# A change to a kernel

A Trainium2 kernel in Tile for eight cores. Each change is traced through the code before it is run; then its result is given, and at the end why.

## The inputs

From the reference program:

~~~python
D_MODEL = 1024
BATCH = 1
SEQ = 512
DEPTH = 1
N_HEADS = 16
N_KV_HEADS = 2
GROUP = N_HEADS // N_KV_HEADS
HEAD_DIM = 64
WINDOW = 128
BLOCK = 128
ATTN_SCALE = 1.0 / math.sqrt(HEAD_DIM)
NEG_INF = -1e30
POOL_WINDOWS = (2, 4, 8, 16)
N_POOL_GROUPS = len(POOL_WINDOWS)
POOL_GROUP = 128
POOL_W = N_POOL_GROUPS * POOL_GROUP
Q_W = N_HEADS * HEAD_DIM
KV_W = N_KV_HEADS * HEAD_DIM
IN_W = Q_W + 2 * KV_W + POOL_W + 2 * D_MODEL
SPLITS = (Q_W, Q_W + KV_W, Q_W + 2 * KV_W, Q_W + 2 * KV_W + POOL_W, Q_W + 2 * KV_W + POOL_W + D_MODEL)
PEER_HEADS = 8
N_KEYS = 128
N_EXPERTS = N_KEYS * N_KEYS
D_KEY = 256
D_HALF = D_KEY // 2
PEER_TOPK = 16
PEER_CHUNK = 128
EPS = 1e-5
kernel_name = 'hybrid_swa_pool_peer_block'
_drawn_inputs = setup_float32
def setup_float32(seed: int = 0) -> dict:
    key = jax.random.key(0)
    ks = jax.random.split(key, 16)
    f32 = jnp.float32
    L = DEPTH
    nrm = lambda k, shape, std: jax.random.normal(k, shape, f32) * std
    return {
        'x': jax.random.normal(ks[0], (BATCH, SEQ, D_MODEL), f32),
        'ln_mix_g': 1.0 + nrm(ks[1], (L, D_MODEL), 0.05),
        'w_in': nrm(ks[2], (L, D_MODEL, IN_W), D_MODEL ** -0.5),
        'b_in': nrm(ks[3], (L, IN_W), 0.02),
        'attn_sinks': nrm(ks[4], (L, N_HEADS), 0.5),
        'w_attn_up': nrm(ks[5], (L, Q_W, D_MODEL), Q_W ** -0.5),
        'w_pool_grp': nrm(ks[6], (L, N_POOL_GROUPS, POOL_GROUP, POOL_GROUP), POOL_GROUP ** -0.5),
        'pool_scale': 1.0 + nrm(ks[7], (L, POOL_W), 0.1),
        'w_pool_up': nrm(ks[8], (L, POOL_W, D_MODEL), POOL_W ** -0.5),
        'w_o': nrm(ks[9], (L, D_MODEL, D_MODEL), D_MODEL ** -0.5),
        'ln_ffn_g': 1.0 + nrm(ks[10], (L, D_MODEL), 0.05),
        'w_query': nrm(ks[11], (L, D_MODEL, PEER_HEADS * D_KEY), D_MODEL ** -0.5),
        'sub_keys': nrm(ks[12], (L, PEER_HEADS, 2, N_KEYS, D_HALF), D_HALF ** -0.5),
        'u_experts': nrm(ks[13], (L, N_EXPERTS, D_MODEL), D_MODEL ** -0.5),
        'v_experts': nrm(ks[14], (L, N_EXPERTS, D_MODEL), PEER_HEADS ** -0.5),
        'ln_final_g': 1.0 + nrm(ks[15], (D_MODEL,), 0.05),
    }
def setup_float32(seed=0):
    import zlib
    import numpy as np
    out = dict(_drawn_inputs(seed))
    spreads = {}
    factors = {'b_in': 2.749, 'attn_sinks': 8.0}
    for name, (base, spread) in spreads.items():
        noise = np.random.default_rng([zlib.crc32(name.encode()), seed]).standard_normal(out[name].shape)
        drawn = base * np.exp(spread * noise) if base else spread * noise
        out[name] = __import__('jax').numpy.asarray(drawn.astype(out[name].dtype))
    for name, factor in factors.items():
        out[name] = (out[name] * factor).astype(out[name].dtype)
    return out
def setup_inputs():
    return {k: jnp.asarray(v).astype(jnp.bfloat16) for k, v in setup_float32(0).items()}
~~~

## The kernel

This version passes the check below. Parts that the changes do not touch are left out, as marked.

~~~python
import math
import concourse.bass as bass
from concourse import mybir
BF = mybir.dt.bfloat16
F32 = mybir.dt.float32
I32 = mybir.dt.int32
F32R = mybir.dt.float32r
OP = mybir.AluOpType
AF = mybir.ActivationFunctionType
AX = mybir.AxisListType
G8 = [list(range(8))]
MESH = ("core_a", "core_b", "hbm")
NEG = -1.0e30
def input_shard_spec():
    return {
        "w_query": (None, None, MESH),
        "sub_keys": (None, MESH, None, None, None),
        "u_experts": (None, MESH, None),
        "v_experts": (None, MESH, None),
    }
def kernel(tc, ins, outs):
    nc = tc.nc
    out = outs[0]
    V, A, P, T, S = nc.vector, nc.scalar, nc.gpsimd, nc.tensor, nc.sync
    x = ins["x"][0]
    w_in = ins["w_in"][0]
    b_in = ins["b_in"]
    w_up = ins["w_attn_up"][0]
    w_grp = ins["w_pool_grp"][0]
    w_pup = ins["w_pool_up"][0]
    w_o = ins["w_o"][0]
    w_q = ins["w_query"][0]
    sub_keys = ins["sub_keys"][0]
    u_e = ins["u_experts"][0]
    v_e = ins["v_experts"][0]
    NOSYNC = mybir.DependencyInfo(mybir.DependencyClass.NoSync, mybir.DependencyReason.DATA)
    SYNC = mybir.DependencyInfo(mybir.DependencyClass.Sync, mybir.DependencyReason.DATA)
    def a2a(dst, src, pattern, stream, **kw):
        with tc.collective(replica_groups=G8, shared_outs=[dst], sems=1, stream=stream) as cc:
            (recv,) = cc.sems
            inc = cc.remote_dma_broadcast_einops(dst, src, remote_sem=recv, **{kw.pop("kind", "rearrange"): pattern}, **kw)
            cc.wait_inc(recv, inc, acquire=[dst])
    def dcol(k):
        return slice(256 * (k // 2) + k % 2, 256 * (k // 2) + 256, 2)
    class Pair:
        def __init__(self, dsts, stream):
            self.cm = tc.collective(replica_groups=G8, shared_outs=list(dsts), sems=len(dsts), stream=stream)
            self.k = len(dsts)
            self.cc = self.cm.__enter__()
            self.n = 0
        def send(self, dst, src, pattern, kind="rearrange"):
            sem = self.cc.sems[self.n]
            self.n += 1
            inc = self.cc.remote_dma_broadcast_einops(dst, src, remote_sem=sem, **{kind: pattern})
            self.cc.wait_inc(sem, inc, acquire=[dst])
            if self.n == self.k:
                self.cm.__exit__(None, None, None)
    pid_s = S.partition_id()
    pid_v = V.partition_id()
    with tc.sbuf_pool(name="c", bufs=1) as C:
        hN = C.tile([64, 4, 2, 128], F32, name="hN")
        hR = C.tile([128, 2, 64, 4], F32, name="hR")
        gfin = C.tile([64, 256], F32, name="gfin")
        uT = C.tile([128, 16, 8, 128], BF, name="uT")
        skT = C.tile([128, 2, 128], BF, name="skT")
        xcut = ((0, 2), (2, 4), (4, 8))
        xall = [C.tile([128, 8, b - a, 64], BF, name=f"xall{a}") for a, b in xcut]
        F_cm = tc.sbuf_pool(name="f", bufs=1)
        F = F_cm.__enter__()
        rG = F.tile([128, 128], BF, name="rG")
        nc.vector.memset(rG[:], 0.0)
        rA = F.tile([32, 128], BF, name="rA")
        rB = F.tile([4, 384], BF, name="rB")
        A.dma_start(out=rG[0:8, :], in_=ins["ln_mix_g"][0].rearrange("(k p) -> k p", p=128))
        xt = F.tile([128, 4, 1024], BF, name="xt")
        for t in range(4):
            S.dma_start(out=xt[:, t, :], in_=x[t * 128:(t + 1) * 128, :])
        wkv = F.tile([128, 8, 128], BF, name="wkv")
        wqz = F.tile([128, 8, 128], BF, name="wqz")
        wpz = F.tile([128, 8, 64], BF, name="wpz")
        wgt = F.tile([128, 8, 256], BF, name="wgt")
        kvh = pid_s // 4
        segs = [
            (wkv[:, :, 0:64], kvh * 64 + 1024, 64),
            (wkv[:, :, 64:128], kvh * 64 + 1152, 64),
            (wqz[:], pid_s * 128, 128),
            (wpz[:], pid_s * 64 + 1280, 64),
            (wgt[:], pid_s * 256 + 1792, 256),
        ]
        w_in3 = w_in.rearrange("(k p) n -> p k n", p=128)
        brow = uT[0:1, 11].rearrange("o k t -> o (k t)")
        gf4 = F.tile([4, 256], BF, name="gf4")
        for n_, (o, src, n) in enumerate(segs):
            S.dma_start(out=o, in_=w_in3[:, :, bass.ds(src, n)])
            if n_ == 1:
                S.dma_start(out=rA[0:30, :], in_=b_in[0].rearrange("(k p) -> k p", p=128))
                S.dma_start(out=rA[30:32, :].rearrange("h (s d) -> h s d", s=2), in_=b_in[0, 1024:1280].rearrange("(s h d) -> h s d", s=2, h=2))
                S.dma_start(out=brow[0:1, 512:528], in_=ins["attn_sinks"][0:1, :])
            if n_ == 2:
                S.dma_start(out=brow[0:1, 0:256].rearrange("o (a b) -> o a b", a=4), in_=b_in[0:1, bass.ds(pid_s * 64 + 1280, 64)].unsqueeze(1).to_broadcast([1, 4, 64]))
            if n_ == 3:
                S.dma_start(out=rB[:, 256:384], in_=ins["pool_scale"][0].rearrange("(k p) -> k p", p=128))
                S.dma_start(out=rB[:, 0:256], in_=ins["ln_ffn_g"][0].rearrange("(k p) -> k p", p=256))
        wg = F.tile([64, 128], BF, name="wg")
        S.dma_start(out=wg[:], in_=w_grp.rearrange("o p n -> (o p) n")[bass.ds(pid_s * 64, 64), :])
        wau = F.tile([128, 8, 1024], BF, name="wau")
        wau3 = w_up.rearrange("(k p) n -> p k n", p=128)
        for h in range(2):
            S.dma_start(out=wau[:, 4 * h:4 * h + 4, :], in_=wau3[:, 4 * h:4 * h + 4, :])
        wpu = F.tile([128, 4, 1024], BF, name="wpu")
        S.dma_start(out=wpu[:], in_=w_pup.rearrange("(k p) n -> p k n", p=128))
        xo = F.tile([64, 1024], BF, name="xo")
        S.dma_start(out=xo[:], in_=x[bass.ds(pid_s * 64, 64), :])
        wos = [F.tile([128, 8, 256], BF, name=f"wo{h}") for h in range(4)]
        wo3 = w_o.rearrange("(k p) n -> p k n", p=128)
        held0, held1, held2 = [], [], []
        S.dma_start(out=gf4[:], in_=ins["ln_final_g"].rearrange("(q f) -> q f", f=256))
        for h in range(4):
            ld = S.dma_start(out=wos[h][:], in_=wo3[:, :, 256 * h:256 * h + 256])
            if h >= 2:
                (held0 if h == 2 else held1).append(ld)
        u3 = u_e.rearrange("(i p) d -> p i d", p=128)
        uns = []
        def u_load(b):
            un = C.tile([128, 2, 1024], BF, name="uv", bufs=8)
            uns.append(un)
            return S.dma_start(out=un[:], in_=u3[:, 2 * b:2 * b + 2, :])
        sk = F.tile([128, 2, 128], BF, name="sk")
        held1.append(u_load(0))
        wq = C.tile([128, 8, 256], BF, name="wq")
        held1.append(u_load(1))
        held1.append(S.dma_start(out=wq[:].rearrange("p (k a) n -> p k (a n)", a=2), in_=w_q.rearrange("(k p a) n -> p k (a n)", p=128, a=2)))
        held1.append(S.dma_start(out=sk[:], in_=sub_keys[0].rearrange("s k d -> k s d")))
        EN = mybir.EngineType
        with tc.psum_pool(name="pf", bufs=1) as PF:
            ms1 = tc.manual_schedule(engines={EN.PE, EN.DVE, EN.Activation, EN.Pool})
            ms1.__enter__()
            def zt(dtype=F32):
                return PF.tile([128, 512], F32, name="z", tag="z", bufs=4)
            def tt_(shape):
                return PF.tile(shape, BF, name="t", tag="t", bufs=2)
            def smt(shape, dt=F32):
                return PF.tile(shape, dt, name="sm", tag="sm", bufs=1)
            ones_bf = C.tile([128, 128], BF, name="ones_bf")
            P.memset(ones_bf[:], 1.0)
            wide = uT[:, 12, 0:4, :].rearrange("p k t -> p (k t)")
            V.memset(wide, 0.0)
            id_bf = C.tile([128, 128], BF, name="id_bf")
            P.affine_select(id_bf[:], ones_bf[:], [[-1, 128]], OP.is_equal, 0.0, base=0, channel_multiplier=1)
            nhalf = C.tile([128, 1], F32, name="nhalf")
            P.memset(nhalf[:], -0.5)
            def warm(n):
                wps = smt([128, 512])
                for _ in range(n):
                    T.matmul(wps[:], ones_bf[:], wide, start=True, stop=True)
            kT = F.tile([128, 640], BF, name="kT")
            V.memset(kT[:, 0:128], 0.0)
            vk = F.tile([128, 5, 64], BF, name="vk")
            V.memset(vk[:, 0, :], 0.0)
            qT = F.tile([128, 512], BF, name="qT")
            w4 = F.tile([128, 4], F32, name="w4")
            for j, w in enumerate((2, 4, 8, 16)):
                P.memset(w4[:, j:j + 1], float(w))
            dio = F.tile([128, 128], F32, name="dio")
            P.iota(dio[:], [[1, 128]], base=0, channel_multiplier=-1, allow_small_or_imprecise_dtypes=True)
            tio = F.tile([128, 128], F32, name="tio")
            P.iota(tio[:], [[1, 128]], base=1, channel_multiplier=0, allow_small_or_imprecise_dtypes=True)
            pms = F.tile([128, 3, 128], BF, name="pms")
            invs = F.tile([128, 512], F32, name="invs")
            def pool_consts():
                gv = pid_v // 2
                wcol = F.tile([128, 2], F32, name="wcol")
                V.tensor_copy(wcol[:, 0:1], w4[:, bass.ds(gv, 1)])
                V.tensor_scalar(wcol[:, 1:2], wcol[:, 0:1], -128.0, None, OP.add)
                cnt = F.tile([128, 128], F32, name="cnt")
                V.tensor_scalar(cnt[:], tio[:], wcol[:, 0:1], None, OP.min)
                V.tensor_scalar(pms[:, 0, :], dio[:], wcol[:, 1:2], None, OP.is_lt)
                lt = F.tile([128, 128], F32, name="lt")
# ... lines 179 to 182 left out
            def pool_consts2(cnt, wcol):
                dg = F.tile([128, 128], BF, name="dg")
                P.tensor_tensor(dg[:], cnt[:], id_bf[:], OP.mult)
                P.tensor_tensor(pms[:, 2, :], pms[:, 1, :], dg[:], OP.subtract)
                dg2 = F.tile([128, 128], BF, name="dg2")
                P.tensor_tensor(dg2[:], id_bf[:], wcol[:, 0:1].to_broadcast([128, 128]), OP.mult)
                P.tensor_tensor(pms[:, 1, :], pms[:, 1, :], dg2[:], OP.subtract)
                P.tensor_copy(invs[:, 16:512], invs[:, 15:16].to_broadcast([128, 496]))
            xnT = F.tile([128, 8, 512], BF, name="xnT")
            gB = uT[:, 14]
            sel8 = uT[:, 13]
            P.affine_select(sel8, ones_bf[:].unsqueeze(1).to_broadcast([128, 8, 128]), [[-1, 8], [0, 128]], OP.is_equal, 0.0, base=0, channel_multiplier=1)
            xns, rss = {}, {}
            pc = pool_consts()
            warm(5)
            def sq(t):
                ss = F.tile([128, 1], F32, name="ss", bufs=4)
                if True:
                    junk = F.tile([128, 1024], BF, name="junk", tag="junk", bufs=1)
                    A.activation(junk[:], xt[:, t, :], AF.Square, accum_out=ss[:])
                else:
                    V.scalar_tensor_tensor(uT[:, 15].rearrange("p k t -> p (k t)"), xt[:, t, :], 1.0, xt[:, t, :], OP.mult, OP.mult, accum_out=ss[:])
                ms = F.tile([128, 1], F32, name="ms", bufs=4)
                P.tensor_scalar(ms[:], ss[:], 1.0 / 1024, 1e-5, OP.mult, OP.add)
                rss[t] = F.tile([128, 1], F32, name="rs", bufs=4)
                P.tensor_tensor(rss[t][:], ms[:], nhalf[:], OP.pow)
            def xn_(t):
                xns[t] = F.tile([128, 1024], BF, name="xn", tag="xn", bufs=3)
                if t == 3:
                    A.activation(xns[t][:], xt[:, t, :], AF.Copy, scale=rss[t][:])
                else:
                    V.tensor_scalar(xns[t][:], xt[:, t, :], rss[t][:], None, OP.mult)
            def xT_(t):
                tp = tt_([128, 8, 128])
                for k in range(8):
                    T.transpose(tp[:, k, :], xns[t][:, k * 128:(k + 1) * 128], id_bf[:])
                xns[t] = tp
            def ev(t):
                V.tensor_tensor(xnT[:, :, t * 128:(t + 1) * 128], xns[t][:], gB, OP.mult)
            gcols = F.tile([128, 32], BF, name="gcols")
            gcols2 = F.tile([128, 12], BF, name="gcols2")
            cB = F.tile([128, 5], F32, name="cB")
            sink = F.tile([128, 2], F32, name="sink")
            nsink = F.tile([128, 2], F32, name="nsink")
            sink16 = F.tile([128, 16], F32, name="sink16")
            gffn = gcols2[:, 0:8]
            pscf = cB[:, 4:5]
            def cols2():
                gq_ = smt([128, 3, 4], BF)
                for a in range(2):
                    T.transpose(gq_[:, a, :], rB[:, a:256:2], id_bf[0:4, 0:4])
                T.transpose(gq_[:, 2, :], rB[:, 256:384], id_bf[0:4, 0:4])
                V.tensor_copy(gcols2[:, 0:8].rearrange("p (k a) -> p a k", a=2), gq_[:, 0:2, :])
                V.tensor_copy(gcols2[:, 8:12], gq_[:, 2, :])
            def cols():
                gq_ = smt([128, 32], BF)
                T.transpose(gq_[:], rA[:], id_bf[0:32, 0:32])
                V.tensor_copy(gcols[:], gq_[:])
                V.tensor_copy(cB[:, 1:2], gcols[:, bass.ds(pid_v // 4 + 30, 1)])
                V.tensor_copy(cB[:, 0:1], gcols[:, bass.ds(pid_v, 1)])
            def sinks():
                sps = smt([128, 16])
                T.matmul(sps[:], ones_bf[0:1, :], brow[0:1, 512:528], start=True, stop=True)
                V.tensor_copy(sink16[:], sps[:])
                V.tensor_copy(sink[:], sink16[:, bass.ds(pid_v * 2, 2)])
                V.tensor_scalar(nsink[:], sink[:], -1.0, None, OP.mult)
# ... lines 249 to 251 left out
            for j in range(2):
                gp_ = PF.tile([128, 512], F32, name="z", tag="z", bufs=4)
                T.matmul(gp_[:], rG[:], sel8[:, 4 * j:4 * j + 4, :].rearrange("p k n -> p (k n)"), start=True, stop=True)
                gps_.append(gp_)
            def zk_quarter(t):
                for k in range(8):
                    T.matmul(zk0[:, t * 128:(t + 1) * 128], wkv[:, k, :], xnT[:, k, t * 128:(t + 1) * 128], start=(k == 0), stop=(k == 7))
            def gB_ev(j):
                V.tensor_copy(gB[:, 4 * j:4 * j + 4, :].rearrange("p k n -> p (k n)"), gps_[j][:])
# ... lines 261 to 269 left out
            zk0 = PF.tile([128, 512], F32, name="z", tag="z", bufs=4)
# ... lines 271 to 278 left out
            mask = F.tile([128, 256], BF, name="mask")
# ... lines 280 to 282 left out
            mask2 = F.tile([128, 2, 2, 256], BF, name="mask2")
# ... lines 284 to 292 left out
            def zhalf(w, h):
                ps = zt()
                for k in range(8):
                    T.matmul(ps[:, 0:256], w[:, k, :], xnT[:, k, 256 * h:256 * h + 256], start=(k == 0), stop=(k == 7))
                return ps
            vT = F.tile([128, 512], BF, name="vT")
            def kv_ev(h, ps):
                so_ = slice(128 + 256 * h, 384 + 256 * h)
                A.activation(kT[0:64, so_], ps[0:64, 0:256], AF.Identity, bias=cB[0:64, 1:2])
                A.activation(kT[64:128, so_], ps[0:64, 0:256], AF.Identity, bias=cB[0:64, 1:2])
            def v_ev(h, ps):
                V.tensor_scalar(vT[64:128, 256 * h:256 * h + 256], ps[64:128, 0:256], cB[64:128, 1:2], None, OP.add)
            def q_ev1(ps):
                V.tensor_scalar(qT[:, 256:512], ps[:, 0:256], cB[:, 0:1], None, OP.add)
            def q_ev(h, ps):
                A.activation(qT[:, 256 * h:256 * h + 256], ps[:, 0:256], AF.Identity, bias=cB[:, 0:1])
            def v_T(h):
                if h == 0:
                    U["vps"] = smt([128, 4, 64], BF)
                vps = U["vps"]
                for b in (2 * h, 2 * h + 1):
                    T.transpose(vps[:, b, :], vT[64:128, b * 128:(b + 1) * 128], id_bf[64:128, 64:128])
            U = {}
            id2 = F.tile([128, 128], BF, name="id2")
            bh = F.tile([128, 4], F32, name="bh")
            def small_cols():
                cols2()
                V.tensor_copy(cB[:, 2:4], gcols[:, bass.ds(pid_v * 2 + 14, 2)])
                V.tensor_copy(cB[:, 4:5], gcols2[:, bass.ds(pid_v // 2 + 8, 1)])
                V.tensor_scalar(id2[:], id_bf[:], 2.0, None, OP.mult)
                V.tensor_scalar(bh[:], cB[:, 0:4], 0.5, None, OP.mult)
            so = F.tile([128, 8, 2, 64], BF, name="so")
            def a_sc(bp):
                sps = [zt(), zt()]
                for h in range(2):
                    T.matmul(sps[h][:], id_bf[:], mask2[:, bp].rearrange("p b k -> p (b k)"), start=True, stop=False)
                    U[2 * bp + h] = sps[h][:].rearrange("p (b k) -> p b k", b=2)
                for c in range(2):
                    b = 2 * bp + c
                    for h in range(2):
                        r = slice(64 * h, 64 * h + 64)
                        T.matmul(U[2 * bp + h][:, c, :], qT[r, b * 128:(b + 1) * 128], kT[r, b * 128:b * 128 + 256], start=False, stop=(c == 1))
            def a_mx(u):
                h = u % 2
                spv = U[u]
                mx = F.tile([128, 2], F32, name="mx", bufs=2)
                V.tensor_reduce(mx[:], spv, AX.X, OP.max)
                nm = F.tile([128, 2], F32, name="nm", bufs=4)
                V.tensor_scalar(nm[:], mx[:], -0.125, nsink[:, h:h + 1], OP.mult, OP.min)
                U[u] = (spv, nm)
            def a_exp(u):
                h = u % 2
                spv, nm = U[u]
                es = F.tile([128, 2], F32, name="es", bufs=4)
                pr = F.tile([128, 2, 256], BF, name="pr", bufs=4)
                sm = F.tile([128, 2], F32, name="sm", bufs=4)
# ... lines 349 to 351 left out
                st_ = F.tile([128, 2], F32, name="st_", bufs=4)
# ... lines 353 to 355 left out
            def a_rc(u):
                es, pr, st_ = U[u]
                rc = F.tile([128, 2], F32, name="rc", bufs=4)
                V.reciprocal(rc[:], st_[:])
                U[u] = (es, pr, rc)
            def a_nrm(u):
                es, pr, sm = U[u]
                for c in range(2):
                    V.tensor_scalar(pr[:, c, :], pr[:, c, :], sm[:, c:c + 1], None, OP.mult)
            def a_T(u):
                es, pr, sm = U[u]
                pt = tt_([128, 2, 2, 128])
                for c in range(2):
                    for kb in range(2):
                        T.transpose(pt[:, c, kb, :], pr[:, c, kb * 128:(kb + 1) * 128], id_bf[:])
                U[u] = pt
            def a_Tev(u, cp=V.tensor_copy):
                pT = F.tile([128, 2, 2, 128], BF, name="pT", bufs=4)
                cp(pT[:], U[u][:])
                U[u] = pT
            def a_pv(bp):
                for c in range(2):
                    b = 2 * bp + c
                    for kb in range(2):
                        for h in range(2):
                            T.matmul(ops[64 * h:64 * h + 64, b * 128:(b + 1) * 128], vk[:, b + kb, :], U[2 * bp + h][:, c, kb, :], start=(kb == 0), stop=(kb == 1))
            s1 = F.tile([128, 8, 2, 64], BF, name="s1")
            pzs = F.tile([128, 4, 64], BF, name="pzs")
            def p_z(t0, ps):
                if ps is None:
                    ps = PF.tile([128, 512], F32, name="ops", tag="o", bufs=1)
                    T.matmul(ps[:, 0:256], ones_bf[0:1, :], brow[0:1, 0:256], start=True, stop=False)
                for t in range(t0, t0 + 2):
                    for k in range(8):
                        T.matmul(ps[:, t * 64:(t + 1) * 64], xnT[:, k, t * 128:(t + 1) * 128], wpz[:, k, :], start=False, stop=(t == 3 and k == 7))
                return ps
            def p_zev(ps):
                A.copy(pzs[:].rearrange("p a b -> p (a b)"), ps[:, 0:256])
            plT = F.tile([128, 512], BF, name="plT", tag="junk", bufs=1)
            def p_band():
                pp = zt()
                U["pp"] = pp
                for t in range(4):
                    if t:
                        T.matmul(pp[0:64, t * 128:(t + 1) * 128], pzs[:, t - 1, :], pms[:, 0, :], start=True, stop=False)
                        T.matmul(pp[0:64, t * 128:(t + 1) * 128], pzs[:, t, :], pms[:, 1, :], start=False, stop=True)
                    else:
                        T.matmul(pp[0:64, 0:128], pzs[:, 0, :], pms[:, 2, :], start=True, stop=True)
            def p_bandev():
                V.tensor_tensor(plT[0:64, :], U["pp"][0:64, :], invs[0:64, :], OP.mult)
            def p_grp():
                yg = zt()
                T.matmul(yg[:], wg[:], plT[0:64, :], start=True, stop=True)
                A.activation(so[:, :, 1, :], yg[:].rearrange("p (s t) -> p s t", s=8), AF.Copy, scale=pscf)
            def gate_mm(g, k0, n, ps):
                if ps is None:
                    ps = zt()
                for k in range(k0, k0 + n):
                    U["gmm"] = T.matmul(ps[:], wgt[:, k, 128 * g:128 * g + 128], xnT[:, k, :], start=(k == 0), stop=(k == 7))
                return ps
            def gate_ev(g, zg):
                A.activation(s1[:, :, g, :], zg[:].rearrange("p (s t) -> p s t", s=8), AF.Tanh, bias=bh[:, 2 + g:3 + g], scale=0.5)
            def gate(g):
                gate_ev(g, gate_mm(g, 0, 8, None))
            def so_ev(bp):
                return A.copy(so[:, 4 * bp:4 * bp + 4, 0, :], ops[:, 256 * bp:256 * bp + 256].rearrange("p (s t) -> p s t", s=4))
            def late(i, dep):
                tc.add_manual_dep(i.ins, dep.ins.name, SYNC, reason="Pool order")
# ... lines 424 to 457 left out
            ones_f = C.tile([128, 128], F32, name="ones_f")
            late(P.memset(ones_f[:], 1.0), x3)
            id_f = C.tile([128, 128], F32, name="id_f")
            late(P.affine_select(id_f[:], ones_f[:], [[-1, 128]], OP.is_equal, 0.0, base=0, channel_multiplier=1), x3)
            io7 = C.tile([128, 256], I32, name="io7")
            late(P.iota(io7[:], [[0, 2], [1, 128]], base=0, channel_multiplier=0), x3)
            bones = C.tile([64, 16, 4], F32, name="bones")
# ... lines 465 to 467 left out
            rep = C.tile([4, 16, 4], BF, name="rep")
            late(P.affine_select(rep[:], ones_bf[0:4, 0:64].rearrange("p (a b) -> p a b", b=4), [[0, 16], [-1, 4]], OP.is_equal, 0.0, base=0, channel_multiplier=1), x3)
            id_r = C.tile([128, 128], F32R, name="id_r")
            late(P.tensor_copy(id_r[:], id_f[:]), x3)
            a_Tev(0)
            a_rc(2)
# ... lines 474 to 483 left out
            ops = PF.tile([128, 512], F32, name="ops", tag="o", bufs=1)
# ... lines 485 to 495 left out
            ro = F.tile([128, 8, 2, 64], BF, name="ro")
            r1 = F.tile([128, 8, 2, 64], BF, name="r1")
            def flat(t):
                return t[:].rearrange("p s a t -> p s (a t)")
# ... lines 500 to 502 left out
            for ld in held0:
                tc.add_manual_dep(ld.ins, U["gmm"].ins.name, SYNC, reason="loads behind the exchange")
# ... lines 505 to 508 left out
            xoT = F.tile([128, 8, 64], BF, name="xoT")
# ... lines 510 to 512 left out
            def u_tr(n, pool=None, act=False, tag="t", mid=None, at=5, dve=False):
                for _ in range(n):
                    i = u_done[0]
                    u_done[0] += 1
                    if pool is not None:
                        up = pool.tile([128, 8, 128], BF, name=tag, tag=tag, bufs=2)
                    elif tag == "t":
                        up = PF.tile([128, 8, 128], BF, name="up", tag="t", bufs=2)
                    else:
                        up = PF.tile([128, 8, 128], BF, name="up", tag="z", bufs=4)
                    for k in range(8):
                        if k == at and mid:
                            mid()
                        T.transpose(up[:, k, :], uns[i // 2][:, i % 2, dcol(k)], id_bf[:])
# ... lines 527 to 531 left out
            for ld in held1:
                tc.add_manual_dep(ld.ins, after.ins.name, SYNC, reason="loads behind the exchange")
            ya = zt()
            yps = [zt(), zt()]
            mB = F.tile([128, 8, 64], BF, name="mB")
            mA = F.tile([128, 8, 64], BF, name="mA")
            mg = F.tile([128, 8, 64], BF, name="mg")
            hs = F.tile([128, 8, 64], BF, name="hs", tag="xn", bufs=3)
            hg = F.tile([128, 8, 64], F32, name="hg", tag="xn", bufs=3)
# ... lines 541 to 543 left out
            r1p = F.tile([128, 4, 64], BF, name="r1p")
# ... lines 545 to 555 left out
            hps = [zt(), PF.tile([128, 512], F32, name="ops", tag="o", bufs=1)]
            for hf in range(2):
                T.matmul(hps[hf][:, 0:256], id2[:], xoT[:, 4 * hf:4 * hf + 4].rearrange("p c t -> p (c t)"), start=True, stop=False)
            for ch in range(2):
                for ct in range(8):
                    for c in range(4 * ch, 4 * ch + 4):
                        T.matmul(hps[ct // 4][:, (ct % 4) * 64:(ct % 4 + 1) * 64], wos[ct // 2][:, c, dcol(ct % 2)], mg[:, c, :], start=False, stop=(ct % 4 == 3 and c == 7))
            hpv = [hps[hf][:, 0:256].rearrange("p (c t) -> p c t", c=4) for hf in range(2)]
            for hf in range(2):
# ... lines 565 to 569 left out
            def nps_mm(k0):
                for k in range(k0, k0 + 4):
                    T.matmul(nps[:], hs[:, k, :], ones_bf[:, 0:1], start=(k == 0), stop=(k == 7))
            nps_mm(0)
            u_tr(1, act=True, mid=lambda: nps_mm(4))
            hms = F.tile([64, 1], F32, name="hms")
            V.tensor_scalar(hms[:], nps[:], 1.0 / 4096, 1e-5, OP.mult, OP.add)
            for hf in range(2):
                V.scalar_tensor_tensor(hg[:, 4 * hf:4 * hf + 4], hpv[hf], 0.5, gffn[:, 4 * hf:4 * hf + 4].unsqueeze(2).to_broadcast([128, 4, 64]), OP.mult, OP.mult)
            hrs = F.tile([64, 1], F32, name="hrs")
            P.tensor_tensor(hrs[:], hms[:], nhalf[0:64, :], OP.pow)
            def hN_t(mp):
                hps = zt()
                for a in range(2):
                    T.transpose(hps[:, 128 * a:128 * a + 128], hR[:, a, 32 * mp:32 * mp + 32, :].rearrange("p t q -> p (t q)"), id_f[:])
                for i in range(2):
                    dst = hN[:, 2 * mp + i].rearrange("p a f -> p (a f)").rearrange("p (f a) -> p a f", a=2)
                    src = hps[64 * i:64 * i + 64, 0:256].rearrange("p (a f) -> p a f", a=2)
                    if mp == 0:
                        A.copy(dst, src)
                    else:
                        V.tensor_copy(dst, src)
            hN_t(0)
            gps = smt([64, 256])
            T.matmul(gps[:], rep[:].rearrange("p a b -> p (a b)"), gf4[:], start=True, stop=True)
            V.tensor_copy(gfin[:], gps[:])
            x2 = F.tile([128, 8, 64], BF, name="x2", tag="xn", bufs=3)
            ag = [xa[:].rearrange("p r k t -> p r (k t)") for xa in xall]
            last = None
            def x2_send():
                nonlocal last
                rb = zt()
                T.matmul(rb[:, 0:64], hrs[:].to_broadcast([64, 128]), id_f[0:64, 0:64], start=True, stop=True)
                ex = Pair(ag, "f")
                for n, (a, b) in enumerate(xcut):
                    sl = slice(a, b)
                    last = V.tensor_tensor(x2[:, sl], hg[:, sl], rb[:, 0:64].unsqueeze(1).to_broadcast([128, b - a, 64]), OP.mult)
                    ex.send(ag[n], x2[:, sl].rearrange("p k t -> p (k t)"), "R p f -> S p R f", "repeat")
            u_tr(1, act=True, mid=x2_send, at=4)
            def ua(b):
                return uT[:, 2 * b:2 * b + 2].rearrange("p i k t -> p i (k t)")
            def u_stage(b):
                ld = S.dma_start(out=ua(b), in_=u3[:, 2 * b:2 * b + 2, :])
                if b >= 4:
                    tc.add_manual_dep(ld.ins, moved[-1].ins.name, NOSYNC, reason="load order")
                held2.append(ld)
            def u_move(b):
                un = C.tile([128, 2, 1024], BF, name="uv", bufs=8)
                uns.append(un)
                moved.append(S.dma_start(out=un[:].bitcast(F32), in_=ua(b).bitcast(F32)))
# ... lines 620 to 632 left out
            iob = C.tile([128, 128, 16], BF, name="iob")
            late(P.iota(iob[:], [[1, 128], [0, 16]], base=0, channel_multiplier=0, allow_small_or_imprecise_dtypes=True), last)
            for ld in held2:
                tc.add_manual_dep(ld.ins, last.ins.name, SYNC, reason="loads behind the exchange")
            u_tr(1, tag="z", act=False, dve=True)
            u_tr(1, act=True)
            hN_t(1)
            skp = PF.tile([128, 2, 128], BF, name="ops", tag="o", bufs=1)
# ... lines 641 to 645 left out
        with tc.psum_pool(name="pb", bufs=1, reuse_waits="tile") as PB, tc.sbuf_pool(name="b", bufs=1, reuse_waits="tile") as B:
            v3 = v_e.rearrange("(i p) d -> p i d", p=128)
            vns = []
            def v_load(b):
                vn = C.tile([128, 2, 1024], BF, name="uv", bufs=8)
                ld = S.dma_start(out=vn[:], in_=v3[:, 2 * b:2 * b + 2, :])
                tc.add_manual_dep(ld.ins, oh_done[b // 4].ins.name, SYNC, reason="loads between the exchanges")
                vns.append(vn)
            def at():
                return PB.tile([128, 512], F32, name="a", tag="a", bufs=4)
            def st(shape, dt=F32):
                return PB.tile(shape, dt, name="s", tag="s", bufs=2)
            qh = B.tile([128, 2, 4, 8, 16], BF, name="qh")
            def xk(k):
                n = next(n for n, (a, b) in enumerate(xcut) if a <= k < b)
                return xall[n][:, :, k - xcut[n][0], :]
            def q_mm(s, a, b, qp):
                for k in range(a, b):
                    T.matmul(qp[:], wq[:, k, s * 128:(s + 1) * 128], xk(k), start=(k == 0), stop=(k == 7))
            def q_all():
                qps = [at(), at()]
                for a, b in xcut:
                    for s in range(2):
                        q_mm(s, a, b, qps[s])
                for s in range(2):
                    o_, i_ = qh[:, s].rearrange("p m r t -> p r m t"), qps[s][:].rearrange("p (r m t) -> p r m t", r=8, m=4)
                    if s == 0:
                        V.tensor_copy(o_, i_)
                    else:
                        A.copy(o_, i_)
            gl = B.tile([128, 16, 512], BF, name="gl")
            glv = gl[:].rearrange("p i (r m t) -> p i r m t", r=8, m=4)
            def u_tile(i):
                ap = at()
                for k in range(8):
                    T.matmul(ap[:], uT[:, i, k, :], xk(k), start=(k == 0), stop=(k == 7))
                A.activation(gl[:, i, :], ap[:], AF.Gelu)
            def scores(m):
                ps = st([128, 2, 128])
                for s in range(2):
                    T.matmul(ps[:, s, :], qh[:, s, m].rearrange("p r t -> p (r t)"), skT[:, s, :], start=True, stop=True)
                pk = B.tile([128, 2, 128], I32, name="pk", bufs=4)
                i = V.scalar_tensor_tensor(pk[:], ps[:].bitcast(I32), -128, io7[:].rearrange("p (s k) -> p s k", s=2), OP.bitwise_and, OP.bitwise_or)
                if m == 2:
                    for ld in held3:
                        tc.add_manual_dep(ld.ins, i.ins.name, SYNC, reason="loads between the exchanges")
                return pk
            def topk(m, pk):
                pkf = pk[:].bitcast(F32)
                top = B.tile([128, 2, 16], F32, name="top", bufs=2)
                tmp = B.tile([128, 2, 128], F32, name="tmp", bufs=2)
# ... lines 697 to 703 left out
                ij = B.tile([128, 2, 16], I32, name="ij", bufs=2)
                V.tensor_scalar(ij[:, 0, :], ti[:, 0, :], 127, 7, OP.bitwise_and, OP.logical_shift_left)
                V.tensor_scalar(ij[:, 1, :], ti[:, 1, :], 127, None, OP.bitwise_and)
                cs = B.tile([128, 100], F32, name="cs", bufs=2)
                ci = B.tile([128, 100], I32, name="ci", bufs=2)
                for (dst, src, op) in ((cs, top, OP.add), (ci, ij, OP.bitwise_or)):
                    for (o, a0, na, nb) in ((0, 0, 4, 16), (64, 4, 12, 3)):
                        V.tensor_tensor(dst[:, o:o + na * nb].rearrange("p (a b) -> p a b", a=na),
                                        src[:, 0, a0:a0 + na].unsqueeze(2).to_broadcast([128, na, nb]),
                                        src[:, 1, 0:nb].unsqueeze(1).to_broadcast([128, na, nb]), op)
                cp = B.tile([128, 100], I32, name="cp", bufs=2)
                V.scalar_tensor_tensor(cp[:], cs[:].bitcast(I32), -16384, ci[:], OP.bitwise_and, OP.bitwise_or)
                cpf = cp[:].bitcast(F32)
                fin = B.tile([128, 16], F32, name="fin", bufs=2)
                tmp2 = B.tile([128, 100], F32, name="tmp2", bufs=2)
                V.max(fin[:, 0:8], cpf)
                nm = B.tile([128, 1], F32, name="nm2", bufs=2)
# ... lines 721 to 723 left out
                th = B.tile([128, 16], F32, name="th", bufs=2)
                A.activation(th[:], fin[:], AF.Tanh, bias=nm[:], scale=0.5)
                fi = fin[:].bitcast(I32)
                se = B.tile([128, 2, 16], I32, name="se", bufs=2)
                V.tensor_scalar(se[:, 0, :], fi, 7, 127, OP.logical_shift_right, OP.bitwise_and)
                V.tensor_scalar(se[:, 1, :], fi, 127, None, OP.bitwise_and)
                sel = B.tile([128, 3, 16], BF, name="sel", bufs=2)
                V.tensor_copy(sel[:, 0:2, :], se[:])
                dn = B.tile([128, 16], F32, name="dn", bufs=2)
                V.tensor_scalar(dn[:], th[:], -1.0, 1.0, OP.mult, OP.add)
                V.reciprocal(dn[:], dn[:])
                ee = B.tile([128, 16], F32, name="ee", bufs=2)
                es = B.tile([128, 1], F32, name="es2", bufs=2)
# ... lines 737 to 739 left out
                sr = B.tile([16, 3, 8, 16], BF, name="sr", bufs=2)
# ... lines 741 to 743 left out
            def g_onehots(m, sr):
# ... lines 745 to 747 left out
                sc = B.tile([128, 3, 16], BF, name="sc", bufs=2)
                V.tensor_copy(sc[:], sp[:])
                oi = B.tile([128, 128, 16], BF, name="oi", bufs=2)
                wj = B.tile([128, 128, 16], BF, name="wj", bufs=2)
                def row(a):
                    return sc[:, a, :].unsqueeze(1).to_broadcast([128, 128, 16])
                oh_done[m] = V.tensor_tensor(wj[:], iob[:], row(1), OP.is_equal)
                V.tensor_tensor(oi[:], iob[:], row(0), OP.is_equal)
# ... lines 756 to 758 left out
            def g_part(m, oi, wj, qs):
                if m not in gst:
                    gst[m] = B.tile([128, 8, 16, 16], BF, name="gs", bufs=2)
                gsv = gst[m][:].rearrange("p s i t -> p t (s i)")
                for q in qs:
                    gp = PB.tile([128, 4, 128], F32, name="g", tag="g", bufs=2)
                    for tt in range(4):
                        t = 4 * q + tt
                        T.matmul(gp[:, tt, :], wj[:, :, t], oi[:, :, t], start=True, stop=True)
                    A.copy(gsv[:, 4 * q:4 * q + 4, :], gp[:])
            def g_send(m):
                gr = B.tile([128, 8, 256], BF, name="gr", bufs=2)
                a2a(gr[:], gst[m][:].rearrange("p s i t -> p s (i t)"), "R p S f -> S p R f", "g")
                return gr
            hhs = {}
            def hh_part(m, gr, i0, n):
                if m not in hhs:
                    hhs[m] = B.tile([128, 16, 8, 16], BF, name="hh", bufs=2)
                V.tensor_tensor(hhs[m][:, i0:i0 + n], glv[:, i0:i0 + n, :, m, :],
                                gr[:].rearrange("p r (i t) -> p i r t", i=16)[:, i0:i0 + n], OP.mult)
            vps_ = {}
            def v_mm(m, d, i0, n):
                if i0 == 0:
                    vps_[m, d] = at()
                yp_ = vps_[m, d]
                for i in range(i0, i0 + n):
                    T.matmul(yp_[:], hhs[m][:, i].rearrange("p r t -> p (r t)"), vns[i // 2][:, i % 2, d * 512:(d + 1) * 512], start=(i == 0), stop=(i == 15))
            def v_ev(m, d, ys):
                yp_ = vps_[m, d]
                if d == 0:
                    A.copy(ys[:, 0:512], yp_[:])
                else:
                    V.tensor_copy(ys[:, 512:768], yp_[:, 0:256])
                    A.copy(ys[:, 768:1024], yp_[:, 256:512])
            def y_send(m, ys):
                yr = B.tile([64, 8, 256], BF, name="yr", bufs=2)
                a2a(yr[:], ys[:], "R (S t) (q f) -> S (t q) R f", "y", sizes={"q": 4, "t": 16})
                return yr
            TS = {}
            def tail_a(m, yr):
                zp = B.tile([64, 256], F32, name="zsum", bufs=1)
                V.tensor_reduce(zp[:], yr[:].rearrange("p r f -> p f r"), AX.X, OP.add)
                z = B.tile([64, 256], F32, name="zz", bufs=2)
                V.tensor_tensor(z[:], zp[:], hN[:, m].rearrange("p a f -> p (a f)"), OP.add)
                jk = B.tile([64, 256], BF, name="jk", bufs=2)
                ss = B.tile([64, 1], F32, name="ss3", bufs=2)
                A.activation(jk[:], z[:], AF.Square, accum_out=ss[:])
                zg = B.tile([64, 256], F32, name="zg", bufs=2)
                V.tensor_tensor(zg[:], z[:], gfin[:], OP.mult)
                TS[m] = (zg, ss)
            def tail_b(m):
                zg, ss = TS[m]
                bp = st([64, 1])
                T.matmul(bp[:], bones[:].rearrange("p a b -> p (a b)"), ss[:], start=True, stop=True)
                ms = B.tile([64, 1], F32, name="ms3", bufs=2)
                V.tensor_scalar(ms[:], bp[:], 1e-5, None, OP.add)
                rs = B.tile([64, 1], F32, name="rs3", bufs=2)
                P.tensor_tensor(rs[:], ms[:], nhalf[0:64, 0:1], OP.pow)
                oo = B.tile([64, 256], BF, name="oo", bufs=2)
                V.tensor_scalar(oo[:], zg[:], rs[:], None, OP.mult)
                og = B.tile([64, 8, 256], BF, name="og", bufs=2)
                a2a(og[:], oo[:], "R p f -> S p R f", "o", kind="repeat")
                TS["st"] = S.dma_start(out=out[0].flatten().rearrange("(r m p f) -> m p r f", r=8, m=4, p=64)[m], in_=og[:])
            pmt = B.tile([128, 16], I32, name="pmt")
            P.iota(pmt[:], [[-1, 16]], base=128, channel_multiplier=1)
            selq = B.tile([128, 8, 16, 8], BF, name="selq")
            P.memset(selq[:], 0.0)
            bones8 = B.tile([128, 16, 8], F32, name="bones8")
            P.memset(bones8[:], 1.0 / 1024)
            P.affine_select(bones8[:], bones8[:], [[-8, 16], [0, 8]], OP.is_ge, 0.0, base=0, channel_multiplier=1)
            P.affine_select(bones8[:], bones8[:], [[8, 16], [0, 8]], OP.is_ge, 0.0, base=7, channel_multiplier=-1)
            wide = B.tile([64, 2, 64, 2], F32, name="wide")
            P.memset(wide[:], 0.0)
            epsc = B.tile([128, 1], F32, name="epsc")
            P.memset(epsc[:], 1e-5)
            def last_consts():
                V.tensor_scalar(pmt[:], pmt[:], 15, None, OP.bitwise_and)
                for q in range(8):
                    V.tensor_scalar(selq[:, q, :, q], pmt[:], 0, None, OP.is_equal)
                for h in range(2):
                    V.tensor_copy(wide[:, h, :, h], id_f[0:64, 0:64])
            def v_cols(ys, c0, n, mid=None):
                ps = at()
                for i in range(16):
                    if i == 8 and mid:
                        mid()
                    T.matmul(ps[:, 0:n], hhs[3][:, i].rearrange("p r t -> p (r t)"), vns[i // 2][:, i % 2, c0:c0 + n], start=(i == 0), stop=(i == 15))
                return A.copy(ys[:, c0:c0 + n], ps[:, 0:n])
            yr3 = [B.tile([128, n], BF, name=f"yr3{n}") for n in (512, 384, 128)]
            def y3_send(ys, i, c0, n):
                y3.send(yr3[i][:], ys[:, c0:c0 + n], "R (S t) f -> S (R t) f")
            def last_tail():
                zp = st([128, 128])
                for h in range(2):
                    T.matmul(zp[:], wide[:, h].rearrange("p t g -> p (t g)"), hN[:, 3, h], start=(h == 0), stop=False)
                bp = st([128, 1])
                for q in range(8):
                    i, c = (0, q) if q < 4 else (1, q - 4) if q < 7 else (2, 0)
                    T.matmul(zp[:], selq[:, q].rearrange("p t q -> p (t q)"), yr3[i][:, 128 * c:128 * c + 128], start=False, stop=(q == 7))
                gp = at()
                for h in range(2):
                    T.matmul(gp[:, 0:128], wide[:, h].rearrange("p t g -> p (t g)"), gfin[:, 128 * h:128 * h + 128], start=(h == 0), stop=(h == 1))
                g8 = B.tile([128, 128], F32, name="g8")
                V.tensor_copy(g8[:], gp[:, 0:128])
                jk = B.tile([128, 128], BF, name="jk8")
                ss = B.tile([128, 1], F32, name="ss8")
                A.activation(jk[:], zp[:], AF.Square, accum_out=ss[:])
                T.matmul(bp[:], bones8[:].rearrange("p a b -> p (a b)"), ss[:], start=True, stop=True)
                sr_ = B.tile([128, 1], F32, name="ms8")
                A.activation(sr_[:], bp[:], AF.Sqrt, bias=epsc[:])
                rs = B.tile([128, 1], F32, name="rs8")
                V.reciprocal(rs[:], sr_[:])
                oo = B.tile([128, 128], BF, name="oo8")
                V.scalar_tensor_tensor(oo[:], zp[:], rs[:], g8[:], OP.mult, OP.mult)
                og = B.tile([64, 8, 256], BF, name="og", bufs=2)
                a2a(og[:], oo[:], "R (p h) f -> S p R (h f)", "o", kind="repeat", sizes={"h": 2})
                S.dma_start(out=out[0].flatten().rearrange("(r m p f) -> m p r f", r=8, m=4, p=64)[3], in_=og[:])
            with tc.manual_schedule(engines={EN.PE, EN.DVE, EN.Activation}):
                def ut(tag="g"):
                    i = u_done[0]
                    if i >= 16:
                        return
                    u_done[0] += 1
                    up = PB.tile([128, 4, 128], F32R, name=tag, tag=tag, bufs=2)
                    un = uns[i // 2][:].bitcast(F32R)
                    for k in range(4):
                        T.transpose(up[:, k, :], un[:, i % 2, k * 128:(k + 1) * 128], id_r[:])
                    A.copy(uT[:, i, :, :].rearrange("p (k a) e -> p k a e", a=2), up[:].bitcast(BF).rearrange("p k (e a) -> p k a e", a=2))
                q_all()
                u_tile(0)
                last_consts()
                pk0 = scores(0)
                pk1 = scores(1)
                u_tile(1)
                ut()
                sr0 = topk(0, pk0)
                u_tile(2)
                ut()
                pk2 = scores(2)
                pk3 = scores(3)
                u_tile(3)
                ut()
                sr1 = topk(1, pk1)
                u_tile(4)
                oh0 = g_onehots(0, sr0)
                ut()
                u_tile(5)
                ut("s")
                u_tile(6)
                ut("s")
                g_part(0, *oh0, (0, 1))
                sr2 = topk(2, pk2)
                oh1 = g_onehots(1, sr1)
                u_tile(7)
                ut("s")
                g_part(0, *oh0, (2, 3))
                gr0 = g_send(0)
                u_tile(8)
                ut("s")
                u_tile(9)
                ut("s")
                u_tile(10)
                ut("s")
                g_part(1, *oh1, (0, 1))
                sr3 = topk(3, pk3)
                oh2 = g_onehots(2, sr2)
                u_tile(11)
                ut("s")
                g_part(1, *oh1, (2, 3))
                gr1 = g_send(1)
                for b in range(8):
                    v_load(b)
                u_tile(12)
                ut("s")
                u_tile(13)
                oh3 = g_onehots(3, sr3)
                hh_part(0, gr0, 0, 4)
                u_tile(14)
                g_part(2, *oh2, (0, 1))
                hh_part(0, gr0, 4, 4)
                hh_part(0, gr0, 8, 4)
                u_tile(15)
                g_part(2, *oh2, (2, 3))
                gr2 = g_send(2)
                hh_part(0, gr0, 12, 4)
                ys0 = B.tile([128, 1024], BF, name="ys", bufs=2)
                v_mm(0, 0, 0, 8)
                g_part(3, *oh3, (0, 1))
                v_mm(0, 0, 8, 8)
                g_part(3, *oh3, (2, 3))
                gr3 = g_send(3)
                hh_part(1, gr1, 0, 16)
                v_ev(0, 0, ys0)
                v_mm(0, 1, 0, 16)
                v_ev(0, 1, ys0)
                yr = y_send(0, ys0)
                grs = [gr0, gr1, gr2, gr3]
                for m in range(1, 4):
                    ys = B.tile([128, 1024], BF, name="ys", bufs=2)
                    v_mm(m, 0, 0, 16)
                    if m < 3:
                        hh_part(m + 1, grs[m + 1], 0, 16)
                    if m == 3:
                        A.copy(ys[:, 0:512], vps_[3, 0][:])
                        a2a(yr3[0][:], ys[:, 0:512], "R (S t) f -> S (R t) f", "y")
                        tail_a(2, yr)
                        def mid():
                            tail_b(2)
                            sqt = B.tile([64, 1], F32, name="sqt")
                            A.activation(sqt[:], ones_f[0:64, 0:1], AF.Sqrt, bias=epsc[0:64, :])
                        v_cols(ys, 512, 384, mid)
                        y3 = Pair([yr3[1][:], yr3[2][:]], "y")
                        y3_send(ys, 1, 512, 384)
                        tc.add_manual_dep(TS["st"].ins, v_cols(ys, 896, 128).ins.name, SYNC, reason="store behind the exchange")
                        y3_send(ys, 2, 896, 128)
                        last_tail()
                        break
                    v_ev(m, 0, ys)
# ... lines 977 to 983 left out
~~~

## The check

Each version is built for the chip and then run in the instruction-level simulator with its race detector on. The run must end, and the outputs must be finite and agree with the reference within bounds. A version can fail by a data race, a semaphore race, a deadlock, NaN or inf, wrong values, a read of memory that it has not written, or a refusal by the build. The simulator fills memory that was never written with NaN and refuses most reads of bytes that still belong to an earlier tile. Tile gives a tile its slot at its first write; tiles of one tag take their slots in the order in which the code first writes them, while other ready work may be reordered; a deadlock over slots is found when the kernel is built.

## Change 1, to the kernel above

~~~diff
--- before.py
+++ after.py
@@ -827,16 +827,14 @@
             P.memset(bones8[:], 1.0 / 1024)
             P.affine_select(bones8[:], bones8[:], [[-8, 16], [0, 8]], OP.is_ge, 0.0, base=0, channel_multiplier=1)
             P.affine_select(bones8[:], bones8[:], [[8, 16], [0, 8]], OP.is_ge, 0.0, base=7, channel_multiplier=-1)
-            wide = B.tile([64, 2, 64, 2], F32, name="wide")
-            P.memset(wide[:], 0.0)
+            hN8 = B.tile([128, 128], F32, name="hN8")
+            g8 = B.tile([128, 128], BF, name="g8")
             epsc = B.tile([128, 1], F32, name="epsc")
             P.memset(epsc[:], 1e-5)
             def last_consts():
                 V.tensor_scalar(pmt[:], pmt[:], 15, None, OP.bitwise_and)
                 for q in range(8):
                     V.tensor_scalar(selq[:, q, :, q], pmt[:], 0, None, OP.is_equal)
-                for h in range(2):
-                    V.tensor_copy(wide[:, h, :, h], id_f[0:64, 0:64])
             def v_cols(ys, c0, n, mid=None):
                 ps = at()
                 for i in range(16):
@@ -849,17 +847,11 @@
                 y3.send(yr3[i][:], ys[:, c0:c0 + n], "R (S t) f -> S (R t) f")
             def last_tail():
                 zp = st([128, 128])
-                for h in range(2):
-                    T.matmul(zp[:], wide[:, h].rearrange("p t g -> p (t g)"), hN[:, 3, h], start=(h == 0), stop=False)
+                T.matmul(zp[:], id_f[:], hN8[:], start=True, stop=False)
                 bp = st([128, 1])
                 for q in range(8):
                     i, c = (0, q) if q < 4 else (1, q - 4) if q < 7 else (2, 0)
                     T.matmul(zp[:], selq[:, q].rearrange("p t q -> p (t q)"), yr3[i][:, 128 * c:128 * c + 128], start=False, stop=(q == 7))
-                gp = at()
-                for h in range(2):
-                    T.matmul(gp[:, 0:128], wide[:, h].rearrange("p t g -> p (t g)"), gfin[:, 128 * h:128 * h + 128], start=(h == 0), stop=(h == 1))
-                g8 = B.tile([128, 128], F32, name="g8")
-                V.tensor_copy(g8[:], gp[:, 0:128])
                 jk = B.tile([128, 128], BF, name="jk8")
                 ss = B.tile([128, 1], F32, name="ss8")
                 A.activation(jk[:], zp[:], AF.Square, accum_out=ss[:])
@@ -928,6 +920,9 @@
                 gr1 = g_send(1)
                 for b in range(8):
                     v_load(b)
+                S.dma_start(out=hN8[:].rearrange("(p h) f -> p h f", h=2), in_=hN[:, 3])
+                S.dma_start(out=g8[:].rearrange("(t q) f -> t q f", q=8),
+                            in_=ins["ln_final_g"].rearrange("(q f) -> q f", f=128).unsqueeze(0).to_broadcast([16, 8, 128]))
                 u_tile(12)
                 ut("s")
                 u_tile(13)
~~~

### Trace

1. The diff, hunk by hunk.
 - Hunk 1 drops `wide` (F32 [64,2,64,2], 1024 B per partition) and its memset. It adds `hN8` (F32 [128,128], 512 B) and `g8` (BF [128,128], 256 B) in pool `B`, default bufs=1.
 - Hunk 1 also drops the two copies of `id_f` into `wide` in `last_consts`.
 - Hunk 2 replaces two matmuls into `zp` (tag "s") by `T.matmul(zp[:], id_f[:], hN8[:], start=True, stop=False)`. It drops `gp = at()` (tag "a"), its two matmuls, the F32 `g8` and its copy.
 - Hunk 3 adds two loads on the SP queue after `v_load(0..7)`: SBUF to SBUF into `hN8`, and DRAM to SBUF into `g8`.

2. Intended layout of `hN8`. The old code had `wide[p,h,t,g]` equal to 1 where t = p and g = h, so `zp` row 2p+h received `hN[p,3,h,:]`. The new load names element (p,h,f) of `hN8[:].rearrange("(p h) f -> p h f", h=2)`, meaning row 2p+h. For p=0 these are rows 0 and 1, for p=31 rows 62 and 63, for p=63 rows 126 and 127. Under the identity `id_f` the result in `zp` would be the same.

3. Intended layout of `g8`. The old `gfin[p]` holds quarter p%4 of the final gain, since `rep` selects p mod 4, and half h of it goes to row 2p+h. With p = 4t+q4, the row is 8t+2q4+h, so it carries gain segment 2q4+h of 128. The new load gives row 8t+q segment q. Intent agrees, and BF holds the BF input exactly.

4. Dtypes and engines. `hN` and `hN8` are both F32; the final gain and `g8` are both BF. Neither SP load casts, so HWDGE's lack of casts is no obstacle. The final `V.scalar_tensor_tensor(oo[:], zp[:], rs[:], g8[:], ...)` has one PSUM tensor and one SBUF tensor, which is legal. The matmul pairs F32 `id_f` with F32 `hN8`.

5. PSUM group. The first matmul into `zp` still carries start=True, and covers all 128 rows and 128 columns; the eight `selq` matmuls follow and q=7 carries stop. `bp` is a separate "s" tile, as previously. Removing one "a" tile only relaxes the four-slot rotation. This closes.

6. Source availability. `hN[:, 3]` is written by `hN_t(1)`: mp=1, i=1 gives index 3, before the `PB` pool opens, through `V.tensor_copy(dst, src)`. Tile tracks that write, so the DMA waits for it. The flat view `"p (f a) -> p a f"` fills natural feature order, agreeing with step 2. `id_f` is made by `affine_select` and is in pool `C`.

7. Could the two loads hang? In the code `v_load(b)` comes before them on SP; it waits for `oh_done[0]` or `oh_done[1]` and for the `uv` slots released by the `u_tr` and `ut` transposes. None of those producers needs `hN8` or `g8`; their only readers are in `last_tail`. No cycle arises from the new lines. Space falls: 1024 + 512 B leave and 512 + 256 B arrive.

8. How does the destination of the first load lie in memory? One partition's row of `hN8` is 128 elements. The rearranged pattern is, in [step, count]: dim 0 [256, 64], dim 1 [128, 2], dim 2 [1, 128]. Dim 1 steps exactly one row, which is a whole partition, and it is not the leading dim. The Trainium skill's DMA page names this form of SBUF-side pattern, `(k p) f -> p k f` being its example: it builds and runs, but the DGE takes the partition from dim 0 only and applies later steps inside that partition's row, so data lands in unrelated SBUF bytes.

9. Running it under that rule. For p=0, h=0 goes to partition 0, bytes 0 to 511 of `hN8`; h=1 goes to partition 0, bytes 512 to 1023 from the start of `hN8`, past its 512 B row. For p=31 it is partition 62, for p=63 partition 126. So the 64 even rows receive h=0, the 64 odd rows receive nothing, and 512 B after `hN8` in each even partition are overwritten.

10. Does an exemption apply? The same page exempts a destination walked through a DGE shape register. Here the destination is a plain static tile view with an immediate shape passed to `S.dma_start`, so nothing printed brings that exemption in.

11. The second load. `g8[:].rearrange("(t q) f -> t q f", q=8)` has dim 0 [1024, 16], dim 1 [128, 8], dim 2 [1, 128]. For t=0 partition 0 receives q=0 in its row and q=1 to 7 in the next 7 × 256 = 1792 B. For t=7 it is partition 56, for t=15 partition 120. Only 16 of 128 rows of `g8` are written. The repeated DRAM source is harmless, since a source may repeat.

12. Does existing code show this form accepted on a plain DMA? The `a2a` patterns such as `"R (S t) (q f) -> S (t q) R f"` regroup partitions through `remote_dma_broadcast_einops`, whose splitting is not shown. The plain printed `S.dma_start` loads keep the partition in dim 0 alone, for example `rA[30:32, :].rearrange("h (s d) -> h s d", s=2)`. The lowering of `sr` in `topk` is left out and is not used here.

13. Who else writes the missing rows? `hN8` and `g8` each have one writer, the load in hunk 3, and no memset. `T.matmul(zp[:], id_f[:], hN8[:], ...)` contracts over all 128 partitions, so odd rows 1, 3, ... 127 are read without ever having been written under those names. Never-written bytes are NaN; otherwise those bytes still belong to an earlier tile. Tile's tracking, if it counts the flat view, sees a full write and adds no protection.

14. Weighing. Values, dtypes, PSUM grouping, ordering and slots all close. The fault is the partition-stepping later dim in both destinations. It holds on every schedule: writes past the tile's row come first, then the read of unwritten rows. Both belong to out-of-bounds or unwritten access. The remaining doubt is whether the builder splits or refuses such a pattern, or the simulator reads it flat; a flat reading would give exact values and a pass. The forecast is a failure by access to memory out of bounds or never written.

Verdict before the run: it reads memory that it has not written, or goes out of bounds (chance of passing: 40 in 100).

### Result

The version read memory that it had not written, or went out of bounds.

~~~text
concourse.bass_interp.WorkerFailure: Worker process crashed during simulation: 1 (exit code 1), 2 (exit code 1), 3 (exit code 1), 4 (exit code 1), 5 (exit code 1), 6 (exit code 1), 8 (exit code 1)
Worker 1 raised ValueError: hN8_951: access pattern [[256, 64], [1, 256]] at element offset 0, with 4-byte elements, spans bytes [0, 1024) of each partition, counted from the tensor's first byte there, but the tensor's bytes there are [0, 512). On trn2 a run past the end does not wrap into the next partition: it lands on whatever is allocated after the tensor in the same one. Keep the access inside the tensor, or allocate one tensor that covers the whole range
(The other workers' errors are in this exception's `raised`, and on stderr.)
~~~

## Trying a fix

Steps 8 and 9 found it: worker 1's [[256, 64], [1, 256]] on hN8_951 folds the row-stepping dim into the run, so 256 × 4 = 1024 bytes meet a 512-byte row. Step 11 finds the same slip in g8. Both destinations need partitions in dim 0 alone.

~~~diff
--- before.py
+++ after.py
@@ -921,7 +921,8 @@
                 for b in range(8):
                     v_load(b)
-                S.dma_start(out=hN8[:].rearrange("(p h) f -> p h f", h=2), in_=hN[:, 3])
-                S.dma_start(out=g8[:].rearrange("(t q) f -> t q f", q=8),
-                            in_=ins["ln_final_g"].rearrange("(q f) -> q f", f=128).unsqueeze(0).to_broadcast([16, 8, 128]))
+                for h in range(2):
+                    S.dma_start(out=hN8[:].rearrange("(p h) f -> p h f", h=2)[:, h, :], in_=hN[:, 3, h, :])
+                for t in range(16):
+                    S.dma_start(out=g8[8 * t:8 * t + 8, :], in_=ins["ln_final_g"].rearrange("(q f) -> q f", f=128))
                 u_tile(12)
                 ut("s")
~~~

Each hN8 load now spans 128 × 4 = 512 bytes on 64 partitions stepped by two in dim 0; together they fill all 128 rows. Sixteen g8 loads fill eight consecutive rows each with the eight gain segments. No space is added. Loads rise from 2 to 18. The remaining risks are that a partition step of two is refused or that a second fault was hidden by the first; both seem small. Chance of passing: 84 in 100.

The patched version passed the check.

The run confirms that both loads, cut so that dim 0 alone steps partitions, give `hN8` and `g8` right values; the patched version was not run on a chip. The patch cures the fault. It gives up the single load per tile, for 2 and 16. The loads of both tiles were cut in one run. `g8` could also take one load per segment, eight in all, stepping eight partitions in dim 0.

## Why change 1 failed

The rule comes from the message and from the Trainium skill's DMA page: the partition is taken from dim 0 only, and a later step stays in that partition's row. Before the change no DMA filled these rows: the matmuls with `wide` placed each half of `hN` and `gfin` on its row.

A chip would be harmed: the page measured on trn2 that such a copy builds and runs and puts data in unrelated SBUF bytes.

The trace in hindsight. The forecast was right. Steps 8 and 9 decided it. The result settles the doubt in step 14 about a flat reading, a split or a refusal: the run rejected the pattern in simulation. The read of unwritten odd rows in step 13 is not what the message reports; the overrun is. The second fault, the `g8` load of step 11, recounts to 8 × 256 = 2048 B against 256 B; the printed message does not report it, and the patched version cuts that load into 16. Step 12 sets aside the unprinted lowering of the collective patterns, and nothing rests on it.

To carry over. When a DMA's SBUF side is viewed through a split of its partition axis, write out [step, count] per dim and check that only dim 0 steps whole rows (the page exempts a destination walked through a DGE shape register); otherwise do the blocking on the DRAM side where there is one, or issue one DMA per residue with a strided dim 0, as `hN8[:].rearrange("(p h) f -> p h f", h=2)[:, h, :]` does, or one per block of consecutive rows, as `g8[8 * t:8 * t + 8, :]` does.
